# A change to a kernel

A Trainium2 kernel in raw Bass. Each change is traced through the code before it is run; then its result is given, and at the end why.

## The inputs

From the reference program:

~~~python
D_MODEL = 2048
BATCH = 1
SEQ = 1024
DEPTH = 1
DEC_BATCH = 8
DEC_SEQ = 8
PAST_LEN = 1024
PAGE_SIZE = 128
HEAD_DIM = 128
DIL_PAIRS = ((128, 1), (512, 4), (2048, 16))
N_GROUPS_A = len(DIL_PAIRS)
HEADS_PER_GROUP_A = 4
N_QH_A = N_GROUPS_A * HEADS_PER_GROUP_A
N_KVH_A = HEADS_PER_GROUP_A
WIDTH_A = HEADS_PER_GROUP_A * HEAD_DIM
WINDOW_MAX = 2048
N_QH_B = 8
N_KVH_B = 2
WIDTH_B = N_QH_B * HEAD_DIM
N_IDX_HEADS = 4
IDX_DIM = 64
TOPK_MAX = 256
BLOCK = 128
ROPE_THETA = 10000.0
EPS = 1e-6
SPLIT_SIZES = (N_QH_A * HEAD_DIM, N_KVH_A * HEAD_DIM, N_KVH_A * HEAD_DIM, WIDTH_A,
               N_QH_B * HEAD_DIM, N_KVH_B * HEAD_DIM, N_KVH_B * HEAD_DIM, WIDTH_B,
               N_IDX_HEADS * IDX_DIM, IDX_DIM, N_IDX_HEADS, D_MODEL, D_MODEL)
D_IN = sum(SPLIT_SIZES)
kernel_name = 'hybrid_dilated_dsa_gated_decode_step'
_drawn_inputs = setup_inputs
def setup_inputs(seed: int = 0) -> dict:
    key = jax.random.key(seed)
    ks = jax.random.split(key, 20)
    n_pages = PAST_LEN // PAGE_SIZE
    n_pool = (5 * DEC_BATCH * n_pages + 3) // 4
    win_buf = min(WINDOW_MAX, PAST_LEN)
    def nrm(k, shape, s=1.0):
        return s * jax.random.normal(k, shape, jnp.float32)
    page_table = jax.random.permutation(ks[7], n_pool)[: DEC_BATCH * n_pages].reshape(DEC_BATCH, n_pages).astype(jnp.int32)
    return {
        'x_prompt': nrm(ks[0], (BATCH, SEQ, D_MODEL)),
        'x_sample': nrm(ks[1], (DEC_BATCH, DEC_SEQ, D_MODEL)),
        'cache_win_k': nrm(ks[2], (DEPTH, DEC_BATCH, win_buf, N_KVH_A, HEAD_DIM)),
        'cache_win_v': nrm(ks[3], (DEPTH, DEC_BATCH, win_buf, N_KVH_A, HEAD_DIM)),
        'cache_k': nrm(ks[4], (DEPTH, n_pool, PAGE_SIZE, N_KVH_B, HEAD_DIM)),
        'cache_v': nrm(ks[5], (DEPTH, n_pool, PAGE_SIZE, N_KVH_B, HEAD_DIM)),
        'cache_idx_k': nrm(ks[6], (DEPTH, n_pool, PAGE_SIZE, IDX_DIM)),
        'page_table': page_table,
        'c_prompt': nrm(ks[8], (BATCH, D_MODEL)),
        'c_sample': nrm(ks[9], (DEC_BATCH, D_MODEL)),
        'g_norm': 1.0 + nrm(ks[10], (DEPTH, D_MODEL), 0.02),
        'w_ada': nrm(ks[11], (DEPTH, D_MODEL, 3 * D_MODEL), D_MODEL ** -0.5),
        'b_ada': nrm(ks[12], (DEPTH, 3 * D_MODEL), 0.02),
        'w_in': nrm(ks[13], (DEPTH, D_MODEL, D_IN), D_MODEL ** -0.5),
        'w_pa': nrm(ks[14], (DEPTH, WIDTH_A, D_MODEL), WIDTH_A ** -0.5),
        'w_pb': nrm(ks[15], (DEPTH, WIDTH_B, D_MODEL), WIDTH_B ** -0.5),
        'w_out': nrm(ks[16], (DEPTH, D_MODEL, D_MODEL), D_MODEL ** -0.5),
        'g_final': 1.0 + nrm(ks[17], (D_MODEL,), 0.02),
    }
def setup_inputs(seed=0):
    import zlib
    import numpy as np
    out = dict(_drawn_inputs(seed))
    spreads = {}
    factors = {'g_norm': 3.166, 'g_final': 2.826}
    for name, (base, spread) in spreads.items():
        noise = np.random.default_rng([zlib.crc32(name.encode()), seed]).standard_normal(out[name].shape)
        drawn = base * np.exp(spread * noise) if base else spread * noise
        out[name] = __import__('jax').numpy.asarray(drawn.astype(out[name].dtype))
    for name, factor in factors.items():
        out[name] = (out[name] * factor).astype(out[name].dtype)
    return out
~~~

## The kernel

This version passes the check below. Parts that the changes do not touch are left out, as marked.

~~~python
from contextlib import ExitStack
import numpy as np
import concourse.bass as bass
from concourse import mybir
F32 = mybir.dt.float32
F32R = mybir.dt.float32r
BF16 = mybir.dt.bfloat16
I32 = mybir.dt.int32
ALU = mybir.AluOpType
ACT = mybir.ActivationFunctionType
AX = mybir.AxisListType.X
P = 128
D = 2048
KT = D // P
SEQ = 1024
NB, NT = 8, 8
SMP = NB * NT
TOK = SEQ + SMP
QT = SEQ // P
TT = QT + 1
PAST = 1024
PAGES = PAST // P
POOL_PAGES = 80
HD = 128
HA, HB, KVB, GRP = 4, 8, 2, 3
IH, ID = 4, 64
# ... lines 27 to 31 left out
CHUNKS = ((0, 384), (384, 736), (736, 1088))
# ... lines 33 to 37 left out
N_IDX = 3
N_MAIN = 44
# ... lines 40 to 45 left out
ADA_C = 256
# ... lines 47 to 52 left out
        half = dim // 2
# ... lines 54 to 98 left out
def need(eng, sem, value):
    if not (isinstance(value, int) and value <= 0):
        eng.wait_ge(sem, value)
def decode_step(nc, ins, outs, scr):
    ctx = ExitStack()
    with ctx:
        base = (nc.sbuf_base + 63) // 64 * 64
        def at(name, shape, dt, off):
            return nc.alloc_sbuf_tensor_at(name, shape, dt, offset=base + off)
        def sem(name):
            return ctx.enter_context(nc.semaphore(name))
        banks = ctx.enter_context(nc.psum_tensor("banks", [P, 8, 512], F32))
        ident = at("ident", [P, P], F32, 0)
# ... lines 112 to 120 left out
        H_HI, H_LO = 4352, 4352 + KT * TOK * 4
        h_hi = at("h_hi", [P, KT, TOK], F32R, H_HI)
        h_lo = at("h_lo", [P, KT, TOK], F32R, H_LO)
        xn_t = at("xn_t", [P, KT, TOK], F32, H_LO)
        W0 = H_LO + KT * TOK * 4
        w_hi = at("w_hi", [P, 2, KT, P], F32R, W0)
        w_lo = at("w_lo", [P, 2, KT, P], F32R, W0 + 16384)
        w_raw = at("w_raw", [P, KT, P], F32, W0 + 32768)
        rot_cos = at("rot_cos", [P, TOK], F32, W0 + 40960)
        rot_sin = at("rot_sin", [P, TOK], F32, W0 + 45312)
        col = at("col", [P, 2, TOK], F32, W0 + 49664)
        rot_a = at("rot_a", [P, 2, 384], F32, W0 + 58368)
        rot_b = at("rot_b", [P, 2, 384], F32, W0 + 61440)
        gate_w = at("gate_w", [P, KT, P], F32, W0 + 40960)
        c_late = at("c_late", [P, KT, 32], F32, W0 + 58368)
        gate_r = at("gate_r", [P, P], F32, W0 + 60416)
        fold_late = at("fold_late", [P, 9], F32, W0 + 60928)
        work = at("work", [P, TOK], F32, W0 + 64512)
        best8 = at("best8", [P, 8], F32, W0 + 68864)
        pages_g = [at(f"pages_g{g}", [P, PAGES // 2, NB, ID], F32, W0 + 8192 + 16384 * g) for g in range(2)]
        past_t = [at(f"past_t{g}", [P, NB // 4, PAST], F32, W0 + 16384 * g) for g in range(2)]
# ... lines 142 to 149 stand in the diff
        qi_t = at("qi_t", [P, 2, TOK], F32, W0 + 49664)
        ki_two = at("ki_two", [P, TOK], F32, W0 + 64512)
        pages_n = at("pages_n", [1, NB * PAGES], I32, 4064)
        x_in = [at(f"x_in{i}", [P, D], F32, off) for i, off in enumerate((W0, W0 + 8192, W0 + 24576))]
        x_sq = at("x_sq", [P, D], F32, W0 + 16384)
        c_rows = at("c_rows", [9, D], F32, W0 + 24576)
        c_silu = at("c_silu", [9, D], F32, W0 + 32768)
        bada_r = at("bada_r", [48, P], F32, W0 + 40960)
        gn_r = at("gn_r", [KT, P], F32, W0 + 41472)
        c_pad = at("c_pad", [P, KT, 32], F32, W0 + 67136)
        ada_w = [at(f"ada_w{i}", [P, KT, ADA_C], F32, off) for i, off in
                 enumerate((W0 + 49664, H_HI + 36864, H_HI + 53248, W0 + 32768))]
        ADA_AT = lambda n: 3 if n % 3 == 1 and n >= 10 else n % 3
        w_aside = at("w_aside", [P, KT, P], F32, W0 + 40960)
        mod_r = at("mod_r", [P, ADA_C], F32, W0 + 66048)
        fold = at("fold", [P, 9], F32, W0 + 67072)
# ... lines 166 to 191 left out
        w_lo_set = sem("w_lo_set")
        chunk_done = sem("chunk_done")
        chunk_free = sem("chunk_free")
        rot_ready = sem("rot_ready")
        rot_set = sem("rot_set")
        idx_landed = sem("idx_landed")
        idx_copies = sem("idx_copies")
        idx_pages = sem("idx_pages")
        idx_zeroed = sem("idx_zeroed")
        wi_turned = sem("wi_turned")
        idx_turned = sem("idx_turned")
        ki_stored = sem("ki_stored")
        idx_copied = sem("idx_copied")
        idx_pair_set = sem("idx_pair_set")
        own_set = sem("own_set")
        score_done = sem("score_done")
        relu_set = sem("relu_set")
        acc_step = sem("acc_step")
        acc_set = sem("acc_set")
        acc_stored = [sem(f"acc_stored{i}") for i in range(2)]
# ... lines 212 to 217 left out
        w_in = ins["w_in"][0]
        w_ada = ins["w_ada"][0]
        def load_tile(sp, t, src, width=P):
            need(sp, w_lo_set, t)
            sp.dma_start(w_raw[:, :, 0:width], src.rearrange("(k p) n -> p k n", p=P)).then_inc(w_landed, 16)
        def raw_of(t):
            return {1: w_aside, N_IDX: w_first}.get(t, w_raw) if isinstance(t, int) else w_raw
        def split_hi(act, t, par, width=P):
# ... lines 226 to 231 left out
            nc.scalar.copy(w_hi[:, par, :, 0:width], raw[:, :, 0:width]).then_inc(w_hi_set, 1)
        def split_lo(dve, t, par, width=P):
            raw = raw_of(t)
            dve.wait_ge(w_hi_set, t + 1)
            nc.vector.tensor_tensor(w_lo[:, par, :, 0:width], raw[:, :, 0:width], w_hi[:, par, :, 0:width],
                                    ALU.subtract).then_inc(w_lo_set, 1)
        def products(pe, t, par, width=P):
            pe.wait_ge(w_lo_set, t + 1)
            for c, (a, b) in enumerate(CHUNKS):
                need(pe, chunk_free, 3 * t + c - 2)
                for k in range(KT):
                    dst = banks[0:width, c, 0:b - a]
                    nc.tensor.matmul(dst, w_hi[:, par, k, 0:width], h_hi[:, k, a:b], start=(k == 0), stop=False)
                    nc.tensor.matmul(dst, w_hi[:, par, k, 0:width], h_lo[:, k, a:b], start=False, stop=False)
                    mm = nc.tensor.matmul(dst, w_lo[:, par, k, 0:width], h_hi[:, k, a:b], start=False,
                                          stop=(k == KT - 1))
                mm.then_inc(chunk_done, 1)
        IDX_BANKS = ((0, 1, 2), (4, 5, 6), (3, 0, 1))
        def first_products(pe, t, part):
            pe.wait_ge(w_lo_set, t + 1)
            for k in part:
                pe.wait_ge(lo_set, k + 1)
                for c, (a, b) in enumerate(CHUNKS):
                    dst = banks[:, IDX_BANKS[t][c], 0:b - a]
                    nc.tensor.matmul(dst, w_hi[:, t, k, :], h_hi[:, k, a:b], start=(k == 0), stop=False)
                    nc.tensor.matmul(dst, w_hi[:, t, k, :], h_lo[:, k, a:b], start=False, stop=False)
# ... lines 258 to 275 stand in the diff
                n, s, bank = b - a, (t + c) % 2, IDX_BANKS[t][c]
                need(dve, rot_set, 3 * t + c - 1)
                dve.wait_ge(chunk_done, 3 * t + c + 1)
                if t == 2:
                    nc.vector.tensor_copy(wi_r[rows:rows + IH, a:b], banks[rows:rows + IH, bank, 0:n])
                for q in range(0, rows, half):
                    o = q + half if q // half % 2 == 0 else q - half
                    nc.vector.tensor_tensor(rot_b[o:o + half, s, 0:n], banks[q:q + half, bank, 0:n],
                                            rot_sin[q:q + half, a:b], ALU.mult)
                nc.vector.tensor_tensor(rot_a[0:rows, s, 0:n], banks[0:rows, bank, 0:n], rot_cos[0:rows, a:b],
                                        ALU.mult).then_inc(chunk_free, 1)
                dve.wait_ge(chunk_free, 3 * t + c + 1)
                if t == 2:
                    nc.vector.tensor_tensor(ki_two[rows:2 * rows, a:b], rot_a[0:rows, s, 0:n], rot_b[0:rows, s, 0:n], ALU.add)
                dst = ki_two if t == 2 else qi_t[:, t, :]
                nc.vector.tensor_tensor(dst[0:rows, a:b], rot_a[0:rows, s, 0:n], rot_b[0:rows, s, 0:n],
                                        ALU.add).then_inc(rot_set, 1)
        def last_products(pe, t, par, b0, part):
            for x in part:
                k = LAST_ORDER[x]
                for c, (a, b) in enumerate(CHUNKS):
                    if x == 0 and b0 == 0:
                        pe.wait_ge(chunk_free, 3 * t + c - 2)
# ... lines 299 to 302 left out
                    if x == KT - 1:
                        mm.then_inc(chunk_done, 1)
            return mm
        def leave_act(act, t, par, earlier, func, b0=0):
            need(act, col_stored[par], 16 * earlier)
            for c, (a, b) in enumerate(CHUNKS):
                act.wait_ge(chunk_done, 3 * t + c + 1)
                act.wait_ge(chunk_free, 3 * t + c)
                nc.scalar.activation(col[:, par, a:b], banks[:, b0 + c, 0:b - a], func).then_inc(chunk_free, 1)
        def leave_rotated(dve, t, par, earlier, rotated, half, rows=P, plain=0, between=None,
                          classes=False):
            need(dve, col_stored[par], 16 * earlier)
            for c, (a, b) in enumerate(CHUNKS):
                n, s = b - a, (par + c) % 2
                need(dve, rot_set, rotated + c - 1)
                dve.wait_ge(chunk_done, 3 * t + c + 1)
# ... lines 319 to 325 left out
                nc.vector.tensor_tensor(rot_a[0:rows, s, 0:n], banks[0:rows, c, 0:n], rot_cos[0:rows, a:b],
                                        ALU.mult).then_inc(chunk_free, 1)
                dve.wait_ge(chunk_free, 3 * t + c + 1)
# ... lines 329 to 340 left out
                add.then_inc(rot_set, 1)
# ... lines 342 to 353 left out
        IDX_SRC = [(w_in[:, COL_QI:COL_QI + P], P), (w_in[:, COL_QI + P:COL_QI + 2 * P], P),
                   (w_in[:, COL_KI:COL_KI + ID + IH], ID + IH)]
        T_QC = T_QA + HA
        RUNS = [(T_QA, 2, "rot", False), (T_QC, 4, "rot", True), (T_KA, 2, "rot", False), (T_VA, 2, ACT.Copy, False),
                (T_ZA, 2, ACT.Silu, False), (T_QB, 4, "rot", True), (T_KB, 1, "rot", False), (T_VB, 1, ACT.Copy, False),
                (T_ZB, 4, ACT.Silu, True), *[(T_G + 8 * n, 4, ACT.Sigmoid, True) for n in range(4)]]
        ROT_ALL = 3 * N_IDX + sum(6 * run[1] for run in RUNS if run[2] == "rot")
        ROUNDS = TOPK // 8 // 8
        LAST_ORDER = (*range(0, 6), *range(12, 15), *range(6, 12), 15)
# ... lines 363 to 369 stand in the diff
        HIDDEN = 4 * TT
        A0 = H_HI
        k_t = at("k_t", [P, HA + KVB, TOK], F32, A0)
        VW = (HA + KVB) * HD
        v_tok = at("v_tok", [P, TT, VW], F32, A0 + 26112)
        q_tile = [at(f"q_tile{i}", [P, HA + HB, P], F32, A0 + off) for i, off in enumerate((53760, 76288))]
        o_tok = [at(f"o_tok{i}", [P, (HA + HB) * HD], F32, A0 + off) for i, off in enumerate((64000, 86528))]
        o_t = [at(f"o_t{i}", [P, HA + HB, P], F32, A0 + off) for i, off in enumerate((70144, 120320))]
        keep_f = at("keep_f", [P, SEQ], F32, A0 + 92672)
        p_small = [at(f"p_small{i}", [P, 4 * P], F32, A0 + 96768 + 2048 * i) for i in range(3)]
        p_big = [at(f"p_big{i}", [P, SEQ], F32, A0 + off) for i, off in enumerate((102912, 82432, 196992))]
        p_t = at("p_t", [P, 2, SEQ], F32, A0 + 112128)
        mask_b = at("mask_b", [P, 4 * P], BF16, A0 + 126464)
        keep_b = at("keep_b", [P, 2, SEQ], BF16, A0 + 130304)
# ... lines 384 to 387 left out
        v_t = at("v_t", [P, HA + KVB, TOK], F32, H_LO)
# ... lines 389 to 466 left out
        C_TURN = lambda m: 5 if m % 2 and m >= NC // 4 else T_BANK
        C_OUT = (7, 2)
        V_STEPS = range(C_LAG, C_LAG + CLS)
        V_BANK = (1, 5)
# ... lines 471 to 499 left out
        def flat(bank, rows, width):
            return banks[0:rows, bank:bank + (width + 511) // 512, :].rearrange("p b n -> p (b n)")[:, 0:width]
        def columns_stored(eng):
            eng.wait_ge(col_stored[0], 16 * ((N_PROJ - N_IDX) // 2))
            eng.wait_ge(col_stored[1], 16 * ((N_PROJ - N_IDX) // 2))
        def store_keys_values(sp, part):
            sp.wait_ge(kv_act, 2 * TT)
            sp.wait_ge(kv_dve, 3 * TT)
            for src, cols, big, small in ((k_tok, (0, 512), "win_k_prompt", "win_k_sample"),
# ... lines 509 to 515 left out
                sp.dma_start(flat_rows(outs[small]), src[0:SMP, QT, a:b]).then_inc(kv_stored, 16)
# ... lines 517 to 529 left out
        def sp_attention(sp):
# ... lines 531 to 557 left out
            for x, (a, b) in enumerate(KV_PARTS):
                sp.dma_start(kiT[:, a:b], proj[2, 0:ID, a:b]).then_inc(kv_landed[x], 16)
            sp.wait_ge(ada_folded, ADA_N + ADA_G)
            sp.dma_start(mask_f[:], ins["mask_p"]).then_inc(small_in, 16)
            sp.wait_ge(w_lo_set, N_PROJ)
# ... lines 563 to 566 left out
            sp.wait_ge(mask_stored, 16 * len(PICKS))
# ... lines 568 to 579 left out
            def load_keep(i):
                sp.dma_start(keep_f[:, 0:(i + 1) * P], scr["keep"][i - 2][:, 0:(i + 1) * P]).then_inc(keep_landed, 16)
            for i in range(QT):
                need(sp, s_done, PER * (i - 1))
                if i == 1:
                    sp.wait_ge(kv_turned, TT)
# ... lines 586 to 604 left out
            sp.wait_ge(s_done, PER * (QT - 1))
            sp.wait_ge(att_stored[0], 16 * QT // 2)
# ... lines 607 to 609 left out
        def act_attention(act):
            nc.scalar.activation(ssum[:, 15:16], epst[:], ACT.Exp)
            def turned_a(t):
                rows = ROWS_OF(t)
                act.wait_ge(kv_turned, t + 1)
                nc.scalar.copy(k_tok[0:rows, t, 0:HA * HD], banks[0:rows, turned_bank(t, 0), :]).then_inc(kv_act, 1)
                nc.scalar.copy(v_tok[0:rows, t, 0:HA * HD], banks[0:rows, turned_bank(t, 1), :]).then_inc(kv_act, 1)
            for t in range(LATE):
                turned_a(t)
            def queries_hi(x):
# ... lines 620 to 622 left out
                nc.scalar.copy(q_hi[:, x % 2], raw).then_inc(q_hi_set, 1)
            def class_weights_out(m):
# ... lines 625 to 628 left out
                nc.scalar.copy(p_t[:, m % 2, 0:n], banks[:, C_TURN(m), 0:n]).then_inc(class_t_out, 1)
            for y in range(NC):
# ... lines 631 to 634 left out
                if y == 2:
                    columns_stored(act)
                    act.wait_ge(mask_stored, 16 * len(PICKS))
# ... lines 638 to 649 left out
                if y in V_STEPS:
                    z = 2 * (y - C_LAG) + 1
                    act.wait_ge(class_v_turned, CLASS_V0 + z + 1)
                    nc.scalar.copy(v_class[z // CLS][:, z % CLS, :], banks[:, V_BANK[z % 2], :]).then_inc(class_v_act, 1)
            for n in range(NJ + LAG):
# ... lines 655 to 659 left out
                if n in K_HI_STEPS:
                    part = K_PART(K_HI_STEPS[n])
                    act.wait_ge(class_pv, CLASS_PV0 + NC)
                    nc.scalar.copy(k_hi[:, :, part], k_t[:, HA:, part]).then_inc(k_hi_set, 1)
                if 0 <= m < NJ and blocks_of(m) <= 4:
# ... lines 665 to 669 left out
                    nc.scalar.copy(p_t[:, m % 2, 0:w], banks[:, t_bank(m, 0), 0:w]).then_inc(t_act, 1)
# ... lines 671 to 693 left out
        def pool_attention(pool):
# ... lines 695 to 736 left out
            for n in range(NJ):
# ... lines 738 to 740 left out
                if n in K_LO_STEPS:
                    part = K_PART(K_LO_STEPS[n])
                    pool.wait_ge(k_hi_set, list(K_LO_STEPS).index(n) + 1)
# ... lines 744 to 758 left out
        def dve_attention(dve):
            def turned_b(t):
# ... lines 761 to 764 left out
                nc.vector.tensor_copy(ki_tok[0:rows, t, :], banks[0:rows, turned_bank(t, 3), 0:ID]).then_inc(kv_dve, 1)
# ... lines 766 to 803 left out
            for n in range(last_step):
# ... lines 805 to 843 left out
                if 0 <= m < NJ:
# ... lines 845 to 848 left out
                    c0 = (h if kind == "A" else HA + h) * HD
# ... lines 850 to 860 left out
        def pe_attention(pe):
            pe.wait_ge(chunk_free, 3 * (N_PROJ - 1))
# ... lines 863 to 872 left out
            for t in range(LATE):
                if t == 1:
                    pe.wait_ge(chunk_free, 3 * N_PROJ)
# ... lines 876 to 881 left out
                if t == 0:
                    pe.wait_ge(chunk_free, 3 * (N_PROJ - 1) + 1)
# ... lines 884 to 902 left out
            def turn_class(z):
# ... lines 904 to 908 left out
                for h in range(HA):
                    tr = nc.tensor.transpose(banks[:, V_BANK[z % 2], h * P:(h + 1) * P],
                                             by_class(v_t[:, h, 0:SEQ])[:, z % CLS, cols], ident[:])
                tr.then_inc(class_v_turned, 1)
# ... lines 913 to 926 left out
            def class_turn_weights(m):
# ... lines 928 to 930 left out
                for b in range(CLASS_JOBS[m][0] + 1):
                    tr = nc.tensor.transpose(banks[:, C_TURN(m), b * P:(b + 1) * P], p_small[m % 3][:, b * P:(b + 1) * P], ident[:])
                tr.then_inc(class_turned, 1)
# ... lines 934 to 946 left out
            def scores(n, outputs):
# ... lines 948 to 957 left out
                if kind == "B" and i >= SPLIT:
                    x, u, kv, width = n // 3, n % 3 - 1, h // (HB // KVB), (i + 1) * P
# ... lines 960 to 992 left out
            def turn_weights(n, half):
# ... lines 994 to 1002 left out
                for b in range(4 * half, min(4 * half + 4, blocks_of(n))):
                    tr = nc.tensor.transpose(banks[:, t_bank(n, half), b % 4 * P:(b % 4 + 1) * P],
                                             p_of(n)[:, b * P:(b + 1) * P], ident[:])
                tr.then_inc(t_done, 1)
            def values(n):
# ... lines 1008 to 1015 left out
                c0 = h * HD if kind == "A" else (HA + h // (HB // KVB)) * HD
# ... lines 1017 to 1021 left out
            def turn_outputs(x):
# ... lines 1023 to 1026 left out
                for y, m in enumerate((a, HA + 2 * a, HA + 2 * a + 1)):
                    tr = nc.tensor.transpose(banks[:, ot_bank(x), (y + 1) * P:(y + 2) * P],
                                             o_tok[i % 2][:, m * P:(m + 1) * P], ident[:])
                tr.then_inc(ot_done, 1)
            for y in range(NC):
                if y == C_LAG:
                    pe.wait_ge(kv_act, 2 * TT)
                    pe.wait_ge(kv_dve, 3 * TT)
# ... lines 1035 to 1138 left out
        KEY_BANK = (6, 7, 4, 5, 6, 7, 6, 7, 0, 1)
# ... lines 1140 to 1149 left out
        def load_rows(sp, b, par, win, pool, landed, win_free=0, pages_free=0):
# ... lines 1151 to 1172 left out
        def sp_sample_early(sp):
# ... lines 1174 to 1176 left out
            sp.dma_start(mask_sf[:], ins["mask_s"]).then_inc(smp_landed, 16)
            sp.dma_start(rep_f[:], ins["rep"]).then_inc(smp_landed, 16)
# ... lines 1179 to 1184 left out
            sp.dma_start(same[:], ins["same"]).then_inc(smp_landed, 16)
# ... lines 1186 to 1189 left out
        def sp_sample(sp):
            for b in range(2, NB):
                load_keys(sp, b, b % 2)
            sp.wait_ge(att_stored[0], 16 * QT // 2)
            sp.wait_ge(att_stored[1], 16 * QT // 2)
# ... lines 1195 to 1202 left out
        def pool_sample(pool):
            pool.wait_ge(pv_done, NJ)
            nc.gpsimd.memset(qa_own[:], 0.0).then_inc(smp_cast, 1)
            nc.gpsimd.tensor_copy(k_s[:], k_t[:, :, SEQ:TOK]).then_inc(smp_cast, 1)
# ... lines 1207 to 1229 left out
        def act_sample(act):
            def keys_out(s, groups):
                for j in groups:
                    act.wait_ge(st_done, s * KU + (j + 1))
                    nc.scalar.copy(kp_t[:, j * 512:(j + 1) * 512], banks[:, KEY_BANK[j], :]).then_inc(kp_act, 1)
            keys_out(0, BY_ACT)
            def body(b, par, half, last):
# ... lines 1237 to 1250 left out
                nc.scalar.copy(pb_t[0:SMP, PAGES, :], banks[0:SMP, 4, 0:SMP]).then_inc(pb_out, 1)
# ... lines 1252 to 1318 left out
        def pe_sample(pe):
            def turn_keys(s, par, groups):
                for j in groups:
# ... lines 1322 to 1329 left out
                    for q in range(4):
# ... lines 1331 to 1336 left out
                        tr = nc.tensor.transpose(banks[:, KEY_BANK[j], q * P:(q + 1) * P], src, ident[:])
                    tr.then_inc(st_done, 1)
# ... lines 1339 to 1343 left out
            def turn_outputs(bank):
                nc.tensor.transpose(banks[:, bank, 0:P], oa_row[:], ident[:])
                nc.tensor.transpose(banks[:, bank, P:P + SMP], ob_row[:], ident[0:SMP, 0:SMP]).then_inc(so_turned, 1)
            def strips():
                return (0, 512, 0), (512, 1024, 1), (1024, NK, 2)
            def body(b, par, half, last):
# ... lines 1350 to 1353 left out
                for a, z, bank in ((0, 512, 0), (512, NKA, 1), (NKA, NKA + SMP, 1)):
                    c0 = a - 512 * bank
# ... lines 1356 to 1361 left out
                for a, z, bank in ((0, 512, 0), (512, NKA, 1), (NKA, NKA + SMP, 1)):
                    c0 = a - 512 * bank
# ... lines 1364 to 1390 left out
                for c in range(TA + 1):
                    n = min(P, NKA + SMP - c * P)
                    tr = nc.tensor.matmul(banks[0:n, 6, c * 32:(c + 1) * 32], pa_s[:, c * P:c * P + n], same[:, 0:32],
                                          start=True, stop=True)
                tr.then_inc(pa_turned, 1)
# ... lines 1396 to 1419 left out
                for c in range(PAGES + 1):
                    for kv in range(KVB):
                        c0 = (HA + kv) * HD
# ... lines 1423 to 1432 left out
        WN = [b - a for a, b in COLS]
# ... lines 1434 to 1512 left out
        def lower_o(dve, ch, g):
            dve.wait_ge(o_hi_set, 3 * ch + g + 1)
            ks, n = slice(4 * g, 4 * g + 4), WN[ch]
            nc.vector.tensor_tensor(o_lo[:, ks, 0:n], o_raw[:, ks, 0:n], o_hi[:, ks, 0:n], ALU.subtract)\
                .then_inc(o_lo_set, 1)
        def higher_o(act, ch, g):
            act.wait_ge(og_set, 3 * ch + g + 1)
            ks, n = slice(4 * g, 4 * g + 4), WN[ch]
            nc.scalar.copy(o_hi[:, ks, 0:n], o_raw[:, ks, 0:n]).then_inc(o_hi_set, 1)
# ... lines 1522 to 1530 left out
        def sp_merge(sp):
            sp.wait_ge(so_done, NB - 1)
            sp.wait_ge(prep_set, 6 * NB)
            for ch, (a, b) in enumerate(COLS):
# ... lines 1535 to 1563 left out
                if ch == 0:
                    sp.wait_ge(gate_copied, 2)
                    sp.dma_start(scr["resid"][0:9, :], gate_nat[:]).then_inc(gate_moved, 16)
# ... lines 1567 to 1574 left out
                if whole < 3:
                    sp.dma_start(y_row[0:SMP, 2, :], x_tiles[QT][0]).then_inc(rows_moved, 16)
# ... lines 1577 to 1592 left out
            for place, j in enumerate(ORDER[OUT]):
                t = TILES[OUT][j]
                for a, b in ((0, BY_SCALAR), (BY_SCALAR, D)):
                    if a:
                        sp.wait_ge(y_norm, TT - 3 + place + 1)
# ... lines 1598 to 1621 left out
        def act_merge(act):
            def split(s, u, q, ks):
# ... lines 1624 to 1627 left out
                nc.scalar.copy(u_hi[u % 2][:, 0:ks, :], u_raw[:, u, 0:ks, :]).then_inc(u_hi_set, 1)
            def upper(ch, c):
                act.wait_ge(m_set, c + (KT * ch + 1))
                nc.scalar.copy(m_hi[:, bass.ds(c, 1), 0:WN[ch]], m_raw[:, bass.ds(c, 1), 0:WN[ch]]).then_inc(m_hi_set, 1)
# ... lines 1632 to 1678 left out
            def scaled(j):
                t = TILES[OUT][j]
                act.wait_ge(y_rstd, OUT + ORDER[OUT].index(j) + 1)
# ... lines 1682 to 1870 left out
        def pe_merge(pe, turn_outputs):
# ... lines 1872 to 1880 left out
            def turn_gates(x):
                if x:
                    pe.wait_ge(gate_copied, x)
                for k in range(KT // 2):
                    tr = nc.tensor.transpose(banks[0:9, 4 + k // 4, k % 4 * P:(k % 4 + 1) * P],
                                             mod_t[:, 2 * KT + x * (KT // 2) + k, :], ident[:])
                tr.then_inc(gate_turned, 1)
# ... lines 1888 to 1953 left out
        def own_queries(act):
            act.wait_ge(idx_zeroed, 1)
            act.wait_ge(rot_set, 6)
            for h in range(IH):
                src = qi_t[ID * (h % 2):ID * (h % 2) + ID, h // 2, SEQ:TOK].rearrange(
                    "p (j b t) -> p j b t", b=2, t=NT)
                for b in range(2):
                    last = nc.scalar.copy(qi_own[ID * b:ID * b + ID, h, :, b * NT:(b + 1) * NT], src[:, :, b, :])
            last.then_inc(own_set, 1)
        def index_scores(dve):
# ... lines 1964 to 1976 stand in the diff
                out = acc[j % 2][:, 0:width]
                for h in range(IH):
                    dve.wait_ge(relu_set, n + 1)
                    need(dve, acc_step, n)
                    if h == 0:
                        nc.vector.tensor_scalar(out, relu_s[:, n % 2, 0:width], wi_tok[:, t, h:h + 1], None,
                                                ALU.mult).then_inc(acc_step, 1)
                    else:
                        nc.vector.scalar_tensor_tensor(out=out, in0=relu_s[:, n % 2, 0:width],
                                                       scalar=wi_tok[:, t, h:h + 1], in1=out, op0=ALU.mult,
                                                       op1=ALU.add).then_inc(acc_step, 1)
                    n += 1
# ... lines 1989 to 1994 stand in the diff
            sp.dma_start(c_rows[0:8, :], ins["c_sample"]).then_inc(small_in, 16)
            sp.dma_start(c_rows[8:9, :], ins["c_prompt"]).then_inc(small_in, 16)
            sp.dma_start(bada_r[:], ins["b_ada"][0].rearrange("(k p) -> k p", p=P)).then_inc(small_in, 16)
            sp.dma_start(gn_r[:], ins["g_norm"][0].rearrange("(k p) -> k p", p=P)).then_inc(small_in, 16)
            sp.dma_start(pages_n[:], ins["page_table"].rearrange("(o b) n -> o (b n)", o=1)).then_inc(small_in, 16)
            sp.dma_start(x_in[0][0:SMP, :], x_tiles[QT][0]).then_inc(x_landed[0], 16)
            def load_x(s):
# ... lines 2002 to 2005 left out
            def load_ada(n):
                need(sp, ada_used, n - 2)
                if n == 10:
                    sp.wait_ge(w_lo_set, 2)
                c0 = n % 2 * D + n // 2 * ADA_C
                sp.dma_start(ada_w[ADA_AT(n)][:], w_ada[:, c0:c0 + ADA_C].rearrange("(k p) n -> p k n", p=P))\
# ... lines 2012 to 2015 left out
            for s in range(3, TT):
# ... lines 2017 to 2019 left out
                if s == 5:
                    sp.wait_ge(c_turned, 1)
                    load_tile(sp, 0, *IDX_SRC[0])
                if s == 7:
                    sp.dma_start(w_aside[:], IDX_SRC[1][0].rearrange("(k p) n -> p k n", p=P)).then_inc(w_aside_landed, 16)
            for n in range(4, ADA_N):
                load_ada(n)
            sp.wait_ge(ada_used, 14)
            load_tile(sp, 2, *IDX_SRC[2])
# ... lines 2029 to 2035 stand in the diff
            for g in range(2):
                sp.dma_start(pages_g[g][:].rearrange("p c b d -> p (c b) d"),
                             scr["pages"][g * NB * PAGES // 2:(g + 1) * NB * PAGES // 2].rearrange("n p d -> p n d"))\
# ... lines 2039 to 2049 stand in the diff
            with sp.Fori(0, N_GATE // 2) as i:
                load_tile(sp, 2 * i + T_G, w_in[:, bass.ds(i * (2 * P) + COL_G, P)])
                sp.wait_ge(rot_set, ROT_ALL)
                sp.wait_ge(ada_used, i + ADA_N)
                sp.dma_start(gate_w[:], w_ada[:, bass.ds(i * P + 2 * D, P)].rearrange("(k p) n -> p k n", p=P))\
                    .then_inc(gate_w_landed, 16)
                load_tile(sp, 2 * i + (T_G + 1), w_in[:, bass.ds(i * (2 * P) + (COL_G + P), P)])
            sp_attention(sp)
        @block.gpsimd
        def _(pool):
            nc.gpsimd.memset(ident[:], 0.0).then_inc(ident_set, 1)
            pool.wait_ge(ident_set, 1)
            nc.gpsimd.affine_select(out=ident[:], in_=ident[:], compare_op=ALU.not_equal, fill=1.0, base=0,
                                    pattern=[[-1, P]], channel_multiplier=1).then_inc(ident_set, 1)
            nc.gpsimd.memset(epst[:], EPS).then_inc(ident_set, 1)
            pool.wait_ge(ident_set, 3)
            nc.gpsimd.tensor_copy(identb[:], ident[:]).then_inc(ident_set, 1)
            pool.wait_ge(small_in, 80)
            for b in range(NB):
                with pool.Fori(0, PAGES) as j:
                    page = pool.value_load(pages_n[0:1, bass.ds(j + b * PAGES, 1)], min_val=0,
                                           max_val=POOL_PAGES - 1)
                    pool.dma_start(scr["pages"][bass.ds(j * NB + b, 1)][0],
# ... lines 2073 to 2081 stand in the diff
            for first, pairs, how, pick in RUNS:
                if pick:
                    if picks:
                        pool.wait_ge(mask_picked, 2 * picks)
                        pool.dma_start(scr["keep"][picks - 1], work[:]).then_inc(mask_stored, 16)
                        pool.wait_ge(mask_stored, 16 * picks)
                    else:
                        pool.wait_ge(acc_stored[0], 16 * 4)
                        pool.wait_ge(acc_stored[1], 16 * 3)
                    pool.dma_start(work[:], scr["score"][picks]).then_inc(work_landed, 16)
                    picks += 1
                with pool.Fori(0, pairs) as i:
                    for u in range(2):
                        par = (first + u) % 2
                        if how == "rot":
                            pool.wait_ge(rot_set, 6 * i + (rotated + 3 * (u + 1)))
                        else:
                            pool.wait_ge(chunk_free, 6 * i + 3 * (first + u + 1))
                        pool.dma_start(scr["proj"][bass.ds(2 * i + (first + u), 1)][0], col[:, par, :])\
# ... lines 2101 to 2104 left out
            pool.dma_start(scr["keep"][picks - 1], work[:]).then_inc(mask_stored, 16)
            pool_attention(pool)
        @block.scalar
        def _(act):
# ... lines 2109 to 2123 left out
            def modulation_rows(n):
                act.wait_ge(ada_used, n + 1)
                need(act, ada_folded, n)
                nc.scalar.copy(mod_r[:], banks[:, 3, 0:ADA_C]).then_inc(mod_r_set, 1)
            def high_rows(ks):
                for k in ks:
                    act.wait_ge(h_set, k + 1)
                    nc.scalar.copy(h_hi[:, k, :], xn_t[:, k, :]).then_inc(hi_set, 1)
# ... lines 2132 to 2139 left out
            turned_rows(TT - 1)
# ... lines 2141 to 2144 left out
            split_hi(act, 1, 1)
            modulation_rows(6)
            high_rows((4, 5))
            modulation_rows(7)
            for n in range(8, ADA_N, 2):
                modulation_rows(n)
                high_rows((n - 2, n - 1))
                modulation_rows(n + 1)
# ... lines 2153 to 2171 stand in the diff
                act.wait_ge(ada_used, g + (ADA_N + 1))
                act.wait_ge(ada_folded, g + ADA_N)
                nc.scalar.copy(gate_r[:], banks[:, 6, 0:P]).then_inc(mod_r_set, 1)
            for first, pairs, how, pick in RUNS:
                last = first + 2 * pairs == N_PROJ
                with act.Fori(0, pairs - last) as i:
                    for u in range(2):
                        t, par = 2 * i + (first + u), (first + u) % 2
                        split_hi(act, t + 1, 1 - par)
                        if how == ACT.Sigmoid and u == 1:
                            gate_rows(i + (first - T_G) // 2)
                        if how != "rot":
                            leave_act(act, t, par, i + (first + u - N_IDX) // 2, how)
            split_hi(act, N_PROJ - 1, (N_PROJ - 1) % 2)
            gate_rows(ADA_G - 1)
            leave_act(act, N_PROJ - 2, N_PROJ % 2, (N_PROJ - N_IDX) // 2 - 1, ACT.Sigmoid)
            leave_act(act, N_PROJ - 1, (N_PROJ - 1) % 2, (N_PROJ - N_IDX) // 2 - 1, ACT.Sigmoid, 3)
            act_attention(act)
        @block.vector
        def _(dve):
# ... lines 2192 to 2215 left out
            def modulation(n):
                dve.wait_ge(ada_folded, 2 * n + 2)
                ks = slice(2 * n, 2 * n + 2)
# ... lines 2219 to 2264 left out
            dve.wait_ge(w_lo_set, 3)
            nc.vector.memset(qi_own[:], 0.0).then_inc(idx_zeroed, 1)
# ... lines 2267 to 2271 left out
            dve.wait_ge(acc_stored[0], 16 * 4)
# ... lines 2273 to 2311 left out
        def _(pe):
# ... lines 2313 to 2318 left out
            nc.tensor.transpose(banks[:, 0, 160:208], bada_r[:], ident[0:48, 0:48]).then_inc(c_turned, 1)
            def turn_rows(s):
# ... lines 2321 to 2323 left out
                for q in range(4):
                    for k in range(4 * q, 4 * q + 4):
                        tr = nc.tensor.transpose(banks[:, X_BANK[q], (k % 4) * P:(k % 4) * P + rows],
                                                 x_in[s % 3][0:rows, k * P:(k + 1) * P], ident[0:rows, 0:rows])
                    tr.then_inc(x_turned_bank, 1)
# ... lines 2329 to 2366 left out
                conditions(2 * m + 4)
                first_products(pe, 1, (2 * m, 2 * m + 1))
                folds(2 * m + 4)
            conditions(15)
            folds(15)
            first_products(pe, 0, (12, 13))
            first_products(pe, 1, (12, 13))
# ... lines 2374 to 2390 stand in the diff
                tr = nc.tensor.matmul(banks[32 * j:32 * j + 16, 5, QT * IH:TT * IH],
# ... lines 2392 to 2430 stand in the diff
            with pe.Fori(0, N_GATE // 2 - 1) as i:
                products(pe, 2 * i + T_G, T_G % 2)
                pe.wait_ge(gate_w_landed, i * 16 + 16)
                pe.wait_ge(mod_r_set, i + ADA_N)
                conditioned(banks[:, 6], c_late, gate_w, P).then_inc(ada_used, 1)
                products(pe, 2 * i + (T_G + 1), (T_G + 1) % 2)
                pe.wait_ge(mod_r_set, i + (ADA_N + 1))
                folded(banks[:, 7, bass.ds(i * 9, 9)], gate_r, fold_late, P).then_inc(ada_folded, 1)
            t0, t1 = N_PROJ - 2, N_PROJ - 1
            pe.wait_ge(w_lo_set, t0 + 1)
# ... lines 2441 to 2444 left out
            pe.wait_ge(w_lo_set, t1 + 1)
# ... lines 2446 to 2466 left out
def kernel(**inputs):
# ... lines 2468 to 2472 left out
    arrays, ins, outs = {}, {}, {}
    given = {name: _np.ascontiguousarray(inputs[name]) for name in _INS}
    given.update(shape_tables())
    for name, a in given.items():
        arrays[f"in_{name}"] = a
        ins[name] = nc.dram_tensor(f"in_{name}", a.shape, _mybir.dt.from_np(a.dtype), kind="ExternalInput").ap()
    for name, shape in _OUTS:
        outs[name] = nc.dram_tensor(f"out_{name}", shape, _mybir.dt.float32, kind="ExternalOutput").ap()
    scr = {name: nc.dram_tensor(f"scratch_{name}", shape, _mybir.dt.float32, kind="Internal").ap()
# ... lines 2482 to 2485 left out
~~~

## The check

Each version is built for the chip and then run in the instruction-level simulator with its race detector on. The run must end, and the outputs must be finite and agree with the reference within bounds. A version can fail by a data race, a semaphore race, a deadlock, NaN or inf, wrong values, a read of memory that it has not written, or a refusal by the build. The simulator fills memory that was never written with NaN and refuses most reads of bytes that still belong to an earlier tile.

## Change 1, to the kernel above

~~~diff
--- before.py
+++ after.py
@@ -142,8 +142,8 @@
         w_first = at("w_first", [P, KT, P], F32, W0 + 24576)
         wi_r = at("wi_r", [P, TOK], F32, W0 + 32768)
         acc = [at(f"acc{i}", [P, TOK], F32, off) for i, off in enumerate((W0 + 58368, W0 + 32768))]
-        wi_tok = at("wi_tok", [P, TT, IH], F32, W0 + 37120)
-        diag = at("diag", [P, P], F32, W0 + 37280)
+        wi_tok = at("wi_tok", [P, TT, IH], F32, W0 + 62720)
+        diag = at("diag", [P, P], F32, W0 + 62912)
         mask_i = at("mask_i", [P, SMP], F32, W0 + 37792)
         qi_own = at("qi_own", [P, IH, NB // 2, 32], F32, W0 + 38400)
         relu_s = at("relu_s", [P, 2, TOK], F32, W0 + 40960)
@@ -258,18 +258,41 @@
                     mm = nc.tensor.matmul(dst, w_lo[:, t, k, :], h_hi[:, k, a:b], start=False, stop=(k == KT - 1))
                     if k == KT - 1:
                         mm.then_inc(chunk_done, 1)
+        def turn_pages(pe, n):
+            need(pe, idx_copied, n - 4)
+            for q in range(4):
+                tr = nc.tensor.transpose(
+                    banks[:, PAGE_BANK[n], q * P:(q + 1) * P],
+                    pages_g[n % 2][:, q, 2 * (n // 2):2 * (n // 2) + 2, :].rearrange("p b d -> p (b d)"), ident[:])
+            tr.then_inc(idx_turned, 1)
+        TURN_AT = {6: 0, 8: 1, 10: 2, 12: 3, 14: 4}
         def third_products(pe):
             t, width = 2, ID + IH
             pe.wait_ge(w_lo_set, t + 1)
             for c, (a, b) in enumerate(CHUNKS):
                 need(pe, chunk_free, c)
                 for k in range(KT):
+                    if c == 2 and k in TURN_AT:
+                        if TURN_AT[k] == 0:
+                            pe.wait_ge(idx_pages, 32)
+                            pe.wait_ge(chunk_free, 6)
+                        turn_pages(pe, TURN_AT[k])
                     dst = banks[0:width, IDX_BANKS[t][c], 0:b - a]
                     nc.tensor.matmul(dst, w_hi[:, 0, k, 0:width], h_hi[:, k, a:b], start=(k == 0), stop=False)
                     nc.tensor.matmul(dst, w_hi[:, 0, k, 0:width], h_lo[:, k, a:b], start=False, stop=False)
                     mm = nc.tensor.matmul(dst, w_lo[:, 0, k, 0:width], h_hi[:, k, a:b], start=False,
                                           stop=(k == KT - 1))
                 mm.then_inc(chunk_done, 1)
+        def early_products(pe, c, ks):
+            t, par = N_IDX, N_IDX % 2
+            a, b = CHUNKS[c]
+            for k in ks:
+                dst = banks[:, c, 0:b - a]
+                nc.tensor.matmul(dst, w_hi[:, par, k, :], h_hi[:, k, a:b], start=(k == 0), stop=False)
+                nc.tensor.matmul(dst, w_hi[:, par, k, :], h_lo[:, k, a:b], start=False, stop=False)
+                mm = nc.tensor.matmul(dst, w_lo[:, par, k, :], h_hi[:, k, a:b], start=False, stop=(k == KT - 1))
+                if k == KT - 1:
+                    mm.then_inc(chunk_done, 1)
         def leave_index(dve, t):
             rows, half = min(IDX_SRC[t][1], P) // ID * ID, ID // 2
             for c, (a, b) in enumerate(CHUNKS):
@@ -363,7 +386,10 @@
         PICKS = [*range(2, QT), QT]
         ROWS_OF = lambda t: SMP if t == QT else P
         WIDTH_OF = lambda t: TOK if t == QT else (t + 1) * P
-        pick_bank = lambda n: 3 * (n % 2) if PICKS[n // IH] == QT else 2 * (n % 4)
+        SCORED = [2, 3, QT, *range(4, QT)]
+        FILL = 4
+        score_bank = lambda n: (n, 3 * (n % 2), 2 + 2 * (n % 3))[(n >= 2 * IH) + (n >= 3 * IH)]
+        PAGE_BANK = (6, 7, 4, 5, 2, 6, 7, 4)
         X_ROWS = lambda s: SMP if s == 0 else P
         X_COLS = lambda s: slice(SEQ, TOK) if s == 0 else slice((s - 1) * P, s * P)
         X_BANK = (4, 5, 6, 2)
@@ -1964,13 +1990,12 @@
             dve.wait_ge(wi_turned, 1)
             nc.vector.tensor_copy(wi_tok[:], banks[:, 5, 0:TT * IH].rearrange("p (t h) -> p t h", h=IH))\
                 .then_inc(idx_pair_set, 1)
-            dve.wait_ge(idx_landed, 2 * 16)
             dve.wait_ge(idx_pair_set, 1)
             n = 0
-            for j, t in enumerate(PICKS):
+            for j, t in enumerate(SCORED):
                 width = WIDTH_OF(t)
                 need(dve, acc_stored[j % 2], 16 * (j // 2))
-                if t == QT:
+                if j == 2:
                     split_lo(dve, N_IDX, N_IDX % 2)
                 if width < TOK:
                     nc.vector.memset(acc[j % 2][:, width:TOK], -BIG)
@@ -1989,6 +2014,8 @@
                 own = mask_i if t == QT else diag
                 tail = acc[j % 2][:, width - ROWS_OF(t):width]
                 dve.wait_ge(acc_step, n)
+                if j == 0:
+                    dve.wait_ge(idx_landed, 2 * 16)
                 nc.vector.tensor_tensor(tail, tail, own[:], ALU.add).then_inc(acc_set, 1)
         @block.sync
         def _(sp):
@@ -2029,7 +2056,6 @@
             sp.dma_start(rot_cos[:], ins["rot"][2]).then_inc(rot_ready, 16)
             sp.dma_start(rot_sin[:], ins["rot"][3]).then_inc(rot_ready, 16)
             sp.wait_ge(w_lo_set, N_IDX)
-            sp.dma_start(diag[:], ins["mask_p"][:, P:2 * P]).then_inc(idx_landed, 16)
             sp.dma_start(mask_i[:], ins["mask_i"]).then_inc(idx_landed, 16)
             sp.wait_ge(chunk_done, 6)
             sp.wait_ge(idx_copies, 16 * NB * PAGES)
@@ -2039,11 +2065,13 @@
                     .then_inc(idx_pages, 16)
             sp.wait_ge(idx_turned, 8)
             sp.dma_start(w_first[:], w_in[:, 0:P].rearrange("(k p) n -> p k n", p=P)).then_inc(w_landed, 16)
+            sp.wait_ge(rot_set, 3 * N_IDX)
+            sp.dma_start(diag[:], ins["mask_p"][:, P:2 * P]).then_inc(idx_landed, 16)
+            sp.wait_ge(acc_stored[1], 16 * 3)
+            load_tile(sp, N_IDX + 1, w_in[:, P:2 * P])
             sp.wait_ge(acc_set, len(PICKS))
             sp.dma_start(rot_cos[:], ins["rot"][0]).then_inc(rot_ready, 16)
             sp.dma_start(rot_sin[:], ins["rot"][1]).then_inc(rot_ready, 16)
-            sp.wait_ge(acc_stored[1], 16 * 3)
-            load_tile(sp, N_IDX + 1, w_in[:, P:2 * P])
             with sp.Fori(1, N_MAIN // 2) as i:
                 for u in range(2):
                     load_tile(sp, 2 * i + (N_IDX + u), w_in[:, bass.ds(i * (2 * P) + u * P, P)])
@@ -2073,9 +2101,9 @@
                                    ins["cache_idx_k"][0, bass.ds(page, 1)][0]).then_inc(idx_copies, 16)
             pool.wait_ge(rot_set, 3 * N_IDX)
             pool.dma_start(scr["proj"][2, 0:ID, :], ki_two[0:ID, :]).then_inc(ki_stored, 16)
-            for j, t in enumerate(PICKS):
+            for j, t in enumerate(SCORED):
                 pool.wait_ge(acc_set, j + 1)
-                pool.dma_start(scr["score"][j], acc[j % 2][:]).then_inc(acc_stored[j % 2], 16)
+                pool.dma_start(scr["score"][PICKS.index(t)], acc[j % 2][:]).then_inc(acc_stored[j % 2], 16)
             pool.wait_ge(ki_stored, 16)
             rotated = 3 * N_IDX
             picks = 0
@@ -2153,19 +2181,20 @@
             high_rows((14, 15))
             split_hi(act, 2, 0, IDX_SRC[2][1])
             own_queries(act)
+            act.wait_ge(chunk_done, 3 * N_IDX)
             for n in range(NB // 2 * PAGES // 4):
                 act.wait_ge(idx_turned, n + 1)
-                nc.scalar.copy(past_t[n // 4][:, n // 2 % 2, n % 2 * 512:(n % 2 + 1) * 512], banks[:, 6 + n % 2, :])\
+                nc.scalar.copy(past_t[n // 4][:, n // 2 % 2, n % 2 * 512:(n % 2 + 1) * 512], banks[:, PAGE_BANK[n], :])\
                     .then_inc(idx_copied, 1)
             n = 0
-            for t in PICKS:
+            for j, t in enumerate(SCORED):
                 width = WIDTH_OF(t)
-                if t == QT:
+                if j == 1:
                     split_hi(act, N_IDX, N_IDX % 2)
                 for h in range(IH):
                     act.wait_ge(score_done, n + 1)
                     need(act, acc_step, n - 1)
-                    nc.scalar.activation(relu_s[:, n % 2, 0:width], flat(pick_bank(n), P, width),
+                    nc.scalar.activation(relu_s[:, n % 2, 0:width], flat(score_bank(n), P, width),
                                          ACT.Relu, scale=IH ** -0.5 * ID ** -0.5).then_inc(relu_set, 1)
                     n += 1
             def gate_rows(g):
@@ -2374,17 +2403,11 @@
             first_products(pe, 0, (14, 15))
             first_products(pe, 1, (14, 15))
             third_products(pe)
-            pe.wait_ge(idx_pages, 32)
-            pe.wait_ge(chunk_free, 6)
-            for n in range(NB // 2 * PAGES // 4):
-                need(pe, idx_copied, n - 1)
-                for q in range(4):
-                    tr = nc.tensor.transpose(
-                        banks[:, 6 + n % 2, q * P:(q + 1) * P],
-                        pages_g[n % 2][:, q, 2 * (n // 2):2 * (n // 2) + 2, :].rearrange("p b d -> p (b d)"), ident[:])
-                tr.then_inc(idx_turned, 1)
+            for n in range(5, 8):
+                turn_pages(pe, n)
             pe.wait_ge(rot_set, 3 * N_IDX)
             four = slice(ID, ID + IH)
+            pe.wait_ge(idx_copied, 4)
             for t in range(QT):
                 nc.tensor.transpose(banks[:, 5, t * IH:(t + 1) * IH], wi_r[four, t * P:(t + 1) * P], ident[four, four])
             for j in range(NB // 2):
@@ -2392,39 +2415,54 @@
                                       wi_r[four, SEQ + 16 * j:SEQ + 16 * j + 16], ident[four, four],
                                       start=True, stop=True)
             tr.then_inc(wi_turned, 1)
-            pe.wait_ge(idx_pair_set, 1)
-            pe.wait_ge(own_set, 1)
-            pe.wait_ge(idx_copied, 8)
             n = 0
-            for t in PICKS[:-1]:
+            early = 0
+            for j, t in enumerate(SCORED):
                 width = WIDTH_OF(t)
+                if t == QT:
+                    pe.wait_ge(own_set, 1)
+                    for h in range(IH):
+                        pe.wait_ge(relu_set, (IH, IH + 2, n - 1, n - 1)[h])
+                        half = slice(ID * (h % 2), ID * (h % 2) + ID)
+                        for a in range(0, PAST, 512):
+                            for x in range(NB // 2):
+                                nc.tensor.matmul(banks[32 * x:32 * x + 32, score_bank(n) + a // 512, :], qi_own[:, h, x, :],
+                                                 past_t[x // 2][:, x % 2, a:a + 512], start=True, stop=True)
+                        for x in range(NB // 2):
+                            c0 = SEQ + 16 * x
+                            mm = nc.tensor.matmul(banks[32 * x:32 * x + 16, score_bank(n) + 2, 0:SMP],
+                                                  qi_t[half, h // 2, c0:c0 + 16], ki_two[half, SEQ:TOK], start=True, stop=True)
+                        mm.then_inc(score_done, 1)
+                        n += 1
+                    continue
                 for h0 in range(0, IH, 2):
-                    need(pe, relu_set, n - 2)
+                    if j == 0 and h0:
+                        pe.wait_ge(idx_copied, 5)
+                    if j == 1 and h0 == 0:
+                        pe.wait_ge(idx_pair_set, 1)
+                        pe.wait_ge(idx_copied, 8)
+                    if j > 2:
+                        pe.wait_ge(relu_set, n if n == 3 * IH else n - 1)
                     for a in range(0, width, 512):
                         b = min(a + 512, width)
                         for h in (h0, h0 + 1):
                             half = slice(ID * (h % 2), ID * (h % 2) + ID)
-                            mm = nc.tensor.matmul(banks[:, pick_bank(n + h % 2) + a // 512, 0:b - a],
+                            mm = nc.tensor.matmul(banks[:, score_bank(n + h % 2) + a // 512, 0:b - a],
                                                   qi_t[half, h // 2, t * P:(t + 1) * P], ki_two[half, a:b],
                                                   start=True, stop=True)
                             if b == width:
                                 mm.then_inc(score_done, 1)
                     n += 2
-            for h in range(IH):
-                need(pe, relu_set, n - (h > 0))
-                half = slice(ID * (h % 2), ID * (h % 2) + ID)
-                for a in range(0, PAST, 512):
-                    for j in range(NB // 2):
-                        nc.tensor.matmul(banks[32 * j:32 * j + 32, pick_bank(n) + a // 512, :], qi_own[:, h, j, :],
-                                         past_t[j // 2][:, j % 2, a:a + 512], start=True, stop=True)
-                for j in range(NB // 2):
-                    c0 = SEQ + 16 * j
-                    mm = nc.tensor.matmul(banks[32 * j:32 * j + 16, pick_bank(n) + 2, 0:SMP], qi_t[half, h // 2, c0:c0 + 16],
-                                          ki_two[half, SEQ:TOK], start=True, stop=True)
-                mm.then_inc(score_done, 1)
-                n += 1
-            pe.wait_ge(relu_set, n - 1)
-            with pe.Fori(0, N_MAIN // 2) as i:
+                    if j > 2:
+                        if early == 0:
+                            pe.wait_ge(w_lo_set, N_IDX + 1)
+                        for x in range(early, early + FILL):
+                            early_products(pe, x // KT, (x % KT,))
+                        early += FILL
+            pe.wait_ge(relu_set, n)
+            early_products(pe, 2, range(KT))
+            products(pe, N_IDX + 1, (N_IDX + 1) % 2)
+            with pe.Fori(1, N_MAIN // 2) as i:
                 for u in range(2):
                     products(pe, 2 * i + (N_IDX + u), (N_IDX + u) % 2)
             pe.wait_ge(c_copied, 6)
~~~

### Trace

1. The hunks, in order.
 - `wi_tok` moves to W0+62720 and `diag` to W0+62912.
 - `turn_pages`, `TURN_AT` and `early_products` are new. `third_products` now makes five page turns inside chunk 2.
 - `pick_bank` gives way to `SCORED`, `FILL`, `score_bank` and `PAGE_BANK`.
 - DVE scores in `SCORED` order. `split_lo` stays at j == 2, and the `idx_landed` wait moves to the first tail add.
 - SP loads `diag` late and loads tile 4 before the rotation tables.
 - Pool stores by `PICKS.index(t)`.
 - ACT adds `chunk_done` 9 before the page copies, and its split of tile 3 moves to j == 1.
 - PE has new score waits, fills banks 0 and 1 with tile 3, and starts its Fori at 1.

2. Bytes of the moved tensors. `wi_tok` takes 9·4·4 = 144 B, 62720 to 62864. `diag` takes 62912 to 63424. `acc[0]` is 58368 to 62720 and `ki_two` begins at 64512, so both are clear. Both lie in `rot_b` (61440 to 64512). Is `rot_b` still live? PE turns `wi_r` only after `rot_set` 9, and DVE writes `wi_tok` after `wi_turned`. SP issues `diag` after `wait_ge(rot_set, 3 * N_IDX)`. The ninth `rot_set` rides on the last add that reads `rot_b`. The next `rot_b` writes are DVE's own, after scoring. No overlap in time.

3. `diag` is first read in the j = 0 tail add, behind `idx_landed` 32, the full sum of both DMAs. The Trainium skill on DMA says only a full count proves landing, and 32 is full for the two together. SP reaches that DMA after `idx_turned` 8, which PE gives before any wait on DVE scoring. No cycle.

4. Page turns inside chunk 2. At k = 6, PE waits `idx_pages` 32 and `chunk_free` 6. Could this hang? The page DMAs wait for `w_lo_set` 3, `chunk_done` 6 and the pool copies, all before chunk_done 9. `chunk_free` 6 comes from `leave_index(0)` and `leave_index(1)`, whose printed waits are `chunk_done` up to 6 and DVE's own counts. The DVE call lines are left out, but `own_queries` already waits for `rot_set` 6 from the same leaves. Nothing printed closes a cycle.

5. Banks for turns: 6, 7, 4, 5, 2, 6, 7, 4. Tile 0 used 0, 1, 2 and tile 1 used 4, 5, 6, all freed by 6. The third tile accumulates in 3, 0, 1, so no turn clears its bits. n = 5 needs `idx_copied` 1 (bank 6), n = 6 needs 2 (bank 7), n = 7 needs 3 (bank 4, last used by n = 2). The first five need no copy, so the ACT wait for `chunk_done` 9 cannot hold back the matmuls that supply it.

6. Why that ACT wait matters: `past_t[0]` is W0 to 8192, over `w_hi[:, 0]`; `past_t[1]` is 16384 to 24576, over `w_lo[:, 0]`. Third products read both. `chunk_done` 9 is attached to their last matmul, and the Trainium skill on TensorE says matmuls complete in program order. `pages_g` lie over parity 1, released by `chunk_done` 6. Covered.

7. Turned weights use bank 5, held by page copy 3 until `idx_copied` 4, which PE awaits. The remaining copies use banks 2, 6, 7, 4. DVE reads bank 5 before `idx_pair_set`; PE waits for it before j = 1.

8. Scores by hand.
 - j = 0, t = 2, width 384, n = 0..3: banks 0 to 3. Banks 0, 1, 3 were emptied by `rot_set` 9; bank 2 has page turn 4, and `idx_copied` 5 precedes n = 2.
 - j = 1, width 512, n = 4..7: banks 4 to 7, after `idx_copied` 8 and `idx_pair_set`.
 - j = 2, t = QT, n = 8: banks 0-2, relu_set 4 covers n = 0..2. n = 9: banks 3-5, relu_set 6 covers n = 3..5. n = 10 awaits 9, n = 11 awaits 10, the reads of n = 8 and 9.
 - j = 3, n = 12: awaits 12, banks 2-3 and 4-5. n = 14: awaits 13, writes 6-7 and 2-3; the latter was read by n = 12. n = 16: awaits 15, writes 4-5 and 6-7, read by 13 and 14.
 - Last pair n = 26, 27: banks 6-7 and 2-3, last used by 23 and 24; relu_set 25 covers both.
 ACT uses the same `score_bank`. Every reuse has its count.

9. QT reads columns 1024 to 1087 over all 128 partitions while PE writes 16 of each 32. Are the others NaN? Bank 2 has n = 2's full rows and bank 5 has n = 5's, both finite.

10. Early products. Bank 0 or 1 was last read by QT, finished by relu_set 12. `w_lo_set` 4 is awaited at first use. ACT splits tile 3 at j = 1 into `w_hi[:, 1]` (old `pages_g[0]`), after seeing `idx_turned` 8; DVE makes the low half at j = 2 in the `w_first` bytes, an aligned in-place subtract. SP issued `w_first` after `idx_turned` 8. QT's `past_t` is parity 0 and untouched. ACT's split waits for nothing from the QT scores, so DVE at j = 2 is fed.

11. Fills: four tiles times two pairs times 4 = 32 = 2·16 k-steps, so chunks 0 and 1 complete, `chunk_done` 10 and 11. Then relu_set 28 frees bank 2, and chunk 2 gives 12. Tile 4 through `products` needs `chunk_free` 10, 11, 12, which are tile 3's leaves. Fori from 1 begins at tile 5. Nothing is skipped or doubled.

12. Tile 4's early load into `w_raw` (32768 to 40960) covers `acc[1]`, `mask_i` and `qi_own`. `acc_stored[1]` 48 means j = 1, 3, 5 are stored, and the j = 5 store follows `acc_set` 6. DVE read `mask_i` at j = 2, and PE's `qi_own` reads preceded those relus. `w_lo_set` 4 holds as well, so `w_first` has landed before the next `w_landed` DMA. `relu_s` starts at 40960; the table reload over it still waits for `acc_set` 7.

13. Stores. Even j gives four and odd j three, matching Pool's later 64 and 48. `PICKS.index(t)` keeps each score in its old row, so mask picks read the right tile. DVE's `acc_stored[j % 2]` waits at j // 2 remain correct. Tile 4's split into parity 0 overwrites `past_t` only after ACT and DVE have consumed the QT scores; the omitted wait lines of `split_hi` are not needed for that.

14. The riskiest new access is the page copy over `w_hi[:, 0]` while third products still run; `act.wait_ge(chunk_done, 3 * N_IDX)` closes it. Next is bank reuse across the three score layouts, closed by the per-n relu counts. No fault follows from any step; the remaining risk is in omitted lines. The forecast is that the version passes.

Verdict before the run: it passes the check (chance of passing: 90 in 100).

### Result

The version passed the check. It also gave the right result on a Trainium2 chip.

## Why change 1 passed

A near version failed with a data race:

~~~text
RaceCondition: Single-core race (core 0)
WRITE(past_t0_78) without proper synchronization with prior op READ(w_hi_62) which is PE instruction #862, but this WRITE is only synchronized with PE instructions through #860.
Prior Instruction I-11664 :  PE Matmult out=[dt.float32@banks_set+512:[[4096, 68], [1, 352]]] in=[dt.float32r@h_lo_60_set+7264:[[17408, 128], [1, 352]], dt.float32r@w_hi_62_set+768:[[4096, 128], [1, 68]]] start_tensor_calc=False stop_tensor_calc=False tile_size=(128, 128) tile_position=(0, 0) 
[cut]
~~~

From that version to this one (the hunks that bear on the fault; 6 others are left out):

~~~diff
--- before.py
+++ after.py
@@ -260,11 +260,11 @@
                         mm.then_inc(chunk_done, 1)
         def turn_pages(pe, n):
-            need(pe, idx_copied, n - 1)
+            need(pe, idx_copied, n - 4)
             for q in range(4):
                 tr = nc.tensor.transpose(
-                    banks[:, 6 + n % 2, q * P:(q + 1) * P],
+                    banks[:, PAGE_BANK[n], q * P:(q + 1) * P],
                     pages_g[n % 2][:, q, 2 * (n // 2):2 * (n // 2) + 2, :].rearrange("p b d -> p (b d)"), ident[:])
             tr.then_inc(idx_turned, 1)
-        TURN_AT = {4: 0, 6: 1, 8: 2, 10: 3, 12: 4, 14: 5}
+        TURN_AT = {6: 0, 8: 1, 10: 2, 12: 3, 14: 4}
         def third_products(pe):
             t, width = 2, ID + IH
@@ -387,7 +387,8 @@
         ROWS_OF = lambda t: SMP if t == QT else P
         WIDTH_OF = lambda t: TOK if t == QT else (t + 1) * P
-        SCORED = [QT, *range(2, QT)]
-        FILL = {3: 2, 4: 3, 5: 3, 6: 4, 7: 4}
-        score_bank = lambda n: 3 * (n % 2) if n < IH else 2 + 2 * (n % 3)
+        SCORED = [2, 3, QT, *range(4, QT)]
+        FILL = 4
+        score_bank = lambda n: (n, 3 * (n % 2), 2 + 2 * (n % 3))[(n >= 2 * IH) + (n >= 3 * IH)]
+        PAGE_BANK = (6, 7, 4, 5, 2, 6, 7, 4)
         X_ROWS = lambda s: SMP if s == 0 else P
         X_COLS = lambda s: slice(SEQ, TOK) if s == 0 else slice((s - 1) * P, s * P)
@@ -2181,7 +2182,8 @@
             split_hi(act, 2, 0, IDX_SRC[2][1])
             own_queries(act)
+            act.wait_ge(chunk_done, 3 * N_IDX)
             for n in range(NB // 2 * PAGES // 4):
                 act.wait_ge(idx_turned, n + 1)
-                nc.scalar.copy(past_t[n // 4][:, n // 2 % 2, n % 2 * 512:(n % 2 + 1) * 512], banks[:, 6 + n % 2, :])\
+                nc.scalar.copy(past_t[n // 4][:, n // 2 % 2, n % 2 * 512:(n % 2 + 1) * 512], banks[:, PAGE_BANK[n], :])\
                     .then_inc(idx_copied, 1)
             n = 0
@@ -2403,8 +2404,9 @@
             first_products(pe, 1, (14, 15))
             third_products(pe)
-            turn_pages(pe, 6)
-            turn_pages(pe, 7)
+            for n in range(5, 8):
+                turn_pages(pe, n)
             pe.wait_ge(rot_set, 3 * N_IDX)
             four = slice(ID, ID + IH)
+            pe.wait_ge(idx_copied, 4)
             for t in range(QT):
                 nc.tensor.transpose(banks[:, 5, t * IH:(t + 1) * IH], wi_r[four, t * P:(t + 1) * P], ident[four, four])
~~~

The easiest place to break is the ACT page copy. `past_t[0]` occupies W0 to W0+8192, the bytes of `w_hi[:, 0]`, and `past_t[1]` occupies those of `w_lo[:, 0]`. `third_products` reads both while `TURN_AT` issues page turns between its matmuls, so `idx_turned` alone does not show that the weights are finished with. `act.wait_ge(chunk_done, 3 * N_IDX)` does: the ninth increment rides on the last k = 15 matmul, and the Trainium skill's TensorE page says matmuls complete in program order.

The near version lacks that wait. Its message names a WRITE of `past_t0` against PE #862, a matmul reading `w_hi` at +768 (6·128, so k = 6), `h_lo` at +7264 (6·1088 + 736, chunk 2) and output +512 (bank 1). There `TURN_AT` has `6: 1`, so a turn stands just before that k step. The write is ordered only through #860, likely the last transpose of turn 1, and the write is likely the n = 1 copy.

The added wait needs the other edits. With `need(pe, idx_copied, n - 1)`, turn 2 inside chunk 2 would need a copy that itself waits for the end of chunk 2. `n - 4` and the five banks 6, 7, 4, 5, 2 let all the inner turns run with no copy made. The deciding rule is in the message and the code.

The trace in hindsight. Step 6 decided it: it named the overlap of `past_t` with parity 0 and the wait that closes it; step 5 showed that the wait cannot starve the inner turns. One detail of step 1 is false: DVE's `split_lo` does not stay at j == 2. It stays with the QT tile, which was j = 6 in `PICKS` and is j = 2 in `SCORED`, so it runs earlier than before. Steps 10 and 12 use the new place correctly, and the verdict does not depend on the slip. The bank counts in step 8 recompute: n = 26 and 27 use banks 6-7 and 2-3, last used by n = 23 and 24, covered by relu_set 25; step 11's fills give 4·2·4 = 32. Step 4 rested on left-out DVE call lines and step 10 on left-out lines of `split_hi`; the pass in the simulator and the right result on the chip settle both doubts about hanging for these inputs.

To carry over. When page turns are moved between the matmuls of a running product, check that whoever copies their result over that product's weight bytes waits for the product's last matmul, not only for the turn, and that the turns inside the product need none of those copies.
